# A change to a kernel

A Trainium2 kernel in raw Bass. Each change is traced through the code before it is run; then its result is given, and at the end why.

## The inputs

From the reference program:

~~~python
D_MODEL = 1024
BATCH = 1
SEQ = 512
DEPTH = 1
DEC_BATCH = 8
DEC_SEQ = 1
PAST_LEN = 1024
PAGE_SIZE = 128
MIX_WIDTH = D_MODEL
MLA_WIDTH = D_MODEL // 2
POOL_WIDTH = MIX_WIDTH - MLA_WIDTH
MLA_HEADS = 4
V_HEAD = MLA_WIDTH // MLA_HEADS
QK_NOPE = 128
QK_ROPE = 64
Q_LORA = 384
KV_LORA = 256
MLA_SCALE = (QK_NOPE + QK_ROPE) ** -0.5
Q_BLOCK = 128
POOL_WINDOWS = (2, 4, 8, 16)
POOL_GROUPS = len(POOL_WINDOWS)
POOL_GROUP_W = POOL_WIDTH // POOL_GROUPS
POOL_STATE = max(POOL_WINDOWS) - 1
N_MEM = 256
MEM_HEADS = 4
MEM_HEAD_DIM = D_MODEL // MEM_HEADS
MEM_SCALE = MEM_HEAD_DIM ** -0.5
D_FF = -(-8 * D_MODEL // (3 * 256)) * 256
IN_WIDTH = Q_LORA + KV_LORA + QK_ROPE + POOL_WIDTH
ROPE_THETA = 10000.0
EPS = 1e-6
kernel_name = "hymba_mla_pool_memxattn_step"
~~~

The reference program's inputs, by name, type and shape:

~~~text
x_prompt: float32 [1, 512, 1024]
x_sample: float32 [8, 1, 1024]
mem_prompt: float32 [1, 256, 1024]
cache_kv_latent: float32 [1, 80, 128, 256]
cache_k_rope: float32 [1, 80, 128, 64]
cache_pool: float32 [1, 8, 15, 512]
cache_mem_k: float32 [1, 8, 256, 4, 256]
cache_mem_v: float32 [1, 8, 256, 4, 256]
page_table: int32 [8, 8]
norm_mix: float32 [1, 1024]
w_in: float32 [1, 1024, 1216]
q_norm: float32 [1, 384]
w_uq: float32 [1, 384, 768]
kv_norm: float32 [1, 256]
w_uk: float32 [1, 256, 4, 128]
w_uv: float32 [1, 256, 4, 128]
w_pool: float32 [1, 4, 128, 128]
pool_scale: float32 [1, 512]
w_out: float32 [1, 1024, 1024]
norm_x: float32 [1, 1024]
mem_norm: float32 [1, 1024]
w_xq: float32 [1, 1024, 1024]
w_mk: float32 [1, 1024, 1024]
w_mv: float32 [1, 1024, 1024]
w_xo: float32 [1, 1024, 1024]
norm_ffn: float32 [1, 1024]
w_gate: float32 [1, 1024, 2816]
w_up: float32 [1, 1024, 2816]
w_down: float32 [1, 2816, 1024]
norm_final: float32 [1024]
~~~

## The kernel

This version passes the check below. Parts that the changes do not touch are left out, as marked.

~~~python
from contextlib import ExitStack
import numpy as np
import concourse.bass as bass
from concourse import mybir
F32 = mybir.dt.float32
F32R = mybir.dt.float32r
I32 = mybir.dt.int32
U32 = mybir.dt.uint32
ALU = mybir.AluOpType
ACT = mybir.ActivationFunctionType
AX = mybir.AxisListType.X
P = 128
# ... lines 13 to 15 left out
NB = 8
# ... lines 17 to 20 left out
NH = 4
# ... lines 22 to 41 left out
SQ = 32
# ... lines 43 to 86 left out
        self.at = {k: n for n, k in enumerate(keys)}
# ... lines 88 to 92 left out
def bank_order():
# ... lines 94 to 117 left out
    o += [("qls",), ("qd",)]
# ... lines 119 to 280 left out
def build(nc, a, consts, outs):
# ... lines 282 to 285 left out
    with ctx:
# ... lines 287 to 294 left out
        def at(name, shape, dt, offset):
            return nc.alloc_sbuf_tensor_at(name, [P] + shape, dt, offset=offset)
# ... lines 297 to 312 left out
        o_rstd = where["at"]
# ... lines 314 to 359 left out
        wukT = keep("wukT", [NH, KVL])
        o_cq = take(6 * RB)
        cqg_hi = at("cqg_hi", [3, T], F32R, o_cq)
        cqg_lo = at("cqg_lo", [3, T], F32R, o_cq + 3 * RB)
        PB = 10 * P * 4
        PT_hi = [at(f"PT_hi{i}", [10, P], F32R, o) for i, o in enumerate((o_wuk, o_rstd))]
        PT_lo = [at(f"PT_lo{i}", [10, P], F32R, o_wuk + PB * (i + 1)) for i in range(2)]
        o_ring = take(20480)
        x_nat = at("x_nat", [5, D], F32, o_ring)
        up = at("up", [4, NST + T], F32, o_ring)
        ws1 = at("ws1", [NST + T], F32, o_ring + 8576)
        ws2 = at("ws2", [NST + T], F32, o_ring + 10720)
        pm = [at(f"pm{i}", [T], F32, o_ring + 12864 + i * RB) for i in range(2)]
        v_hi = at("v_hi", [4, PW], F32R, o_ring)
        v_lo = at("v_lo", [4, PW], F32R, o_ring + 8192)
        prob = [at(f"prob{i}", [(i + 1) * P], F32, o) for i, o in
                enumerate((o_tmp + 1024, o_tmp + 1536, o_ring + 16384, o_ring + 17920))]
        o_ol = take(4 * RB)
        cq = at("cq", [3, T], F32, o_ol)
        qx = at("qx", [2, T], F32, o_ol)
        krx = at("krx", [T], F32, o_ol + 3 * RB)
        inv_diag = [at(f"inv_diag{i}", [P], F32, o_tmp + o) for i, o in enumerate((0, 512, 3584))] + [perm]
        kn_hi = at("kn_hi", [NH, TP], F32R, b0)
        kn_lo = at("kn_lo", [NH, TP], F32R, b0 + 8192)
        qr = at("qr", [NH, T], F32R, b0 + 16384)
        o_b3 = b0 + 16384 + 4 * RB
        pm_hi = [A_hi[:, 4 + g, :] for g in range(4)]
        pm_lo = [A_lo[:, 4 + g, :] for g in range(4)]
        wuk_raw = at("wuk_raw", [2, NH * NOPE], F32, a0)
        gains = at("gains", [P], F32, a0 + 4096)
        x_sq = at("x_sq", [4, D], F32, a0 + KD * RB)
        x_sq2 = at("x_sq2", [D], F32, a0 + 4 * RB)
        cp_nat = at("cp_nat", [PW], F32, a0 + 4096 + 512)
        c_nat = at("c_nat", [4, KVL], F32, a0 + KD * RB)
        kr_nat = at("kr_nat", [4, RP], F32, a0 + KD * RB + 4096)
        smp_nat = at("smp_nat", [KVL + RP], F32, a0 + KD * RB + 5120)
        us_nat = at("us_nat", [PW], F32, a0)
        ut_nat = at("ut_nat", [PW], F32, a0 + 2048)
# ... lines 398 to 403 stand in the diff
        cp_T = at("cp_T", [4, NB * NST], F32, o_pool)
        copies = at("copies", [P // SQ, P // SQ, SQ], F32, o_pool + TPP * RP * 4)
        CB, RPB = TPP * KVL * 4, TPP * RP * 4
        take(2 * RPB)
        c_at = [g0, g0 + CB, o_ol, o_b3, o_cq, o_ring, o_ring + CB, o_rstd]
        r_at = [g0 + 2 * CB, o_rstd + PB, o_pool + RPB, o_pool, o_cq + CB, o_cq + CB + RPB, o_ring + 2 * CB, o_wuk]
        past_c = [at(f"past_c{b}", [TPP, KVL], F32, c_at[b]) for b in range(NB)]
        past_r = [at(f"past_r{b}", [TPP, RP], F32, r_at[b]) for b in range(NB)]
        turned_c = at("turned_c", [2, TPP, KVL // SQ, SQ], F32, b0)
        turned_r = at("turned_r", [2, TPP, RP // SQ, SQ], F32, b0 + 2 * CB)
        o_s = b0 + 2 * (CB + RPB)
        S = at("S", [TPP, SQ], F32, o_s)
        own_nat = at("own_nat", [KVL], F32, o_s + 1024)
        PT = at("PT", [TPP, NB, NH], F32, o_s + 2048)
        S_part = [at(f"S_part{i}", [TPP * SQ], F32, o_keys + 1024 * i) for i in range(2)]
        o_rows = at("o_rows", [KVL], F32, o_keys + 2048)
        PS = TPP * SQ + NH
        P_pad = at("P_pad", [NB * PS], F32, b0)
        ols_hi = at("ols_hi", [2, NH, NB], F32R, o_s + 3072)
        ols_lo = at("ols_lo", [2, NH, NB], F32R, o_s + 3328)
        qrs = at("qrs", [NB, NH], F32, take(128))
        qs = at("qs", [NH, NB], F32, take(128))
        g_end = where["at"]
        where["at"] = g0
        q_hi = keep("q_hi", [KD, TP], F32R)
        q_lo = keep("q_lo", [KD, TP], F32R)
        m_nat = at("m_nat", [2, D], F32, g0)
        m_sq = at("m_sq", [2, D], F32, g0 + 8192)
        m_diag = at("m_diag", [2, P], F32, o_tmp)
        mT_hi = keep("mT_hi", [KD, NMEM], F32R)
        mT_lo = keep("mT_lo", [KD, NMEM], F32R)
        o_kv = take(3 * 8192)
        kv_at = [o_kv + 8192 * i for i in range(3)] + [a0 + 4 * RB * i for i in range(4)] + [b0 + 16384, g0, g0 + 16384]
        kv_slot = [at(f"kv_slot{i}", [2, D], F32, o) for i, o in enumerate(kv_at)]
        mv_hi = at("mv_hi", [2, 2, MD], F32R, o_kv)
        mv_lo = at("mv_lo", [2, 2, MD], F32R, o_kv + 4096)
        PTc_hi = at("PTc_hi", [2, TP], F32R, o_kv + 8192)
        PTc_lo = at("PTc_lo", [2, TP], F32R, o_kv + 12288)
# ... lines 442 to 446 left out
        q_nat = at("q_nat", [2, MD], F32, o_rstd)
        prod = at("prod", [MD], F32, o_rstd + 6144)
# ... lines 449 to 461 left out
        q_by = [at(f"q_by{i}", [2, MD], F32, o) for i, o in enumerate((o_rstd + 2048, o_rstd + 4096, o_tmp, take(2048)))]
# ... lines 463 to 501 left out
        val = sem("val")
# ... lines 503 to 521 left out
        q_zero = sem("q_zero")
        q_built = sem("q_built")
# ... lines 524 to 530 left out
        inv_placed = sem("inv_placed")
# ... lines 532 to 563 left out
        def pt_parts(i):
            cut = [(0, min(i + 1, 3), slice(i, i + 3 * min(i, 2) + 1, 3))]
            return cut + [(3, 4, slice(7, 8))] if i == 3 else cut
        def gain(row):
            return gT[:, row:row + 1]
        def full(eng, key):
            eng.wait_ge(bank_full[BANK[key] % RING], fill_count[key])
            return bank(key)
# ... lines 572 to 591 left out
        def freed(eng, key):
            if key[0] == "xt":
                copied(eng, key[1])
            elif key[0] in BY_LOW:
                eng.wait_ge(lo, SPLIT[key] + 1)
            elif key[0] in BY_REST:
                eng.wait_ge(rest_lo, REST[key] + 1)
            elif key[0] in BY_VALUE:
                eng.wait_ge(val, VAL[BY_VALUE[key[0]](*key[1:])] + 1)
            elif key[0] == "sc":
                eng.wait_ge(part_set, key[1] + 1)
            elif key[0] == "sx":
                eng.wait_ge(sig_set, 2 * key[1] + 1)
            else:
                eng.wait_ge(bank_free[BANK[key] % RING], free_count[key])
        def frees(ins, key):
            assert key in free_count
            ins.then_inc(bank_free[BANK[key] % RING], 1)
# ... lines 610 to 655 left out
        def used(eng, s):
# ... lines 657 to 662 left out
            elif s >= S_FFN:
                j, i = divmod(s - S_FFN, 2)
                full(eng, ("gu"[i], j, 1))
            elif s >= S_XO:
                full(eng, ("xo", s - S_XO, 1))
            elif s >= S_MEM:
# ... lines 669 to 673 left out
            elif s >= S_XQ:
                full(eng, ("xq", s - S_XQ, 1))
            elif s >= S_OUT:
                full(eng, ("o", OUT_ORDER[s - S_OUT], 1))
            elif S_OUT0 <= s < S_UVS:
                full(eng, ("o", s - S_OUT0, 0))
            elif s >= S_UK:
# ... lines 681 to 701 left out
        def pair_free(eng, q):
            if q >= NPAIR:
                eng.wait_ge(product, q - NPAIR + 1)
            elif PAIR_AT[q] < 6:
# ... lines 706 to 708 left out
        def home_free(eng, s):
# ... lines 710 to 712 left out
            elif s >= SPL:
# ... lines 714 to 742 left out
        def _(sp):
            def load_w(s):
                if S_DOWN <= s < S_DOWN + 2:
                    sp.wait_ge(piece_lo, PIECE["B22", NF - 2] + 1)
                elif S_DOWN + 2 <= s < S_DOWN + 4:
                    sp.wait_ge(piece_lo, PIECE["B22", NF - 1] + 1)
                elif s >= RAW:
# ... lines 750 to 757 left out
            for i in (0, 1):
                half = slice(i * 512, (i + 1) * 512)
# ... lines 760 to 772 left out
            for i in range(NPG):
                rows = slice(i * P // NPG, (i + 1) * P // NPG)
# ... lines 775 to 784 left out
            for s in range(S_OUT + 3, S_XQ + 2):
# ... lines 786 to 789 left out
                elif s < S_OUT + 8:
# ... lines 791 to 797 left out
            for i in range(2, len(MEM_TILES) + 2):
# ... lines 799 to 805 left out
                elif i in (9, 10, 11):
                    spent(sp, 8, 1)
                    load_kv(NB + i - 8)
                elif i in (12, 13):
                    full(sp, ("cs", 1, 1))
                    load_kv(NB + i - 8)
                elif i in (14, 15):
                    sp.wait_ge(v_used, i - 13)
                    load_kv(NB + i - 8)
            def load_b(j):
                if j == J0 + 1:
                    sp.wait_ge(w_lo, 2 * S_DOWN)
                elif j > J0 + 1:
# ... lines 819 to 841 left out
        def _(gp):
# ... lines 843 to 849 left out
            def squares(norm, src, chunks, at_, acc=acc, sq=sq):
                prev = {"nkv": None, "nq": "nkv", "nx": "nq", "nf": "nx"}[norm]
                chunks = list(chunks)
                for c in chunks:
                    for f in (0, 1):
# ... lines 855 to 861 left out
                        else:
                            step(gp.tensor_tensor(sq[:, :], x, x, ALU.mult))
                            ins = gp.tensor_tensor(acc[:, c0:c1], acc[:, c0:c1], sq[:, :], ALU.add)
# ... lines 865 to 877 left out
            gp.memset(q_diag[:, :], 0.0).then_inc(q_zero, 1)
            gp.wait_ge(q_zero, 1)
            gp.memset(place[:, :], 0.0).then_inc(q_zero, 1)
            gp.wait_ge(q_zero, 2)
            squares("nkv", "ckv", range(2), lambda c: cT[:, c, :])
            gp.wait_ge(ids_in, 16 * NPG)
            gp.wait_ge(rope_in, 16 * 3)
            gp.tensor_scalar(row_ids[:, :], page_ids[:, :], float(PAGE // TPP), row_in_page[:, 0:1],
                             ALU.mult, ALU.add).then_inc(rows_known, 1)
            gp.wait_ge(rows_known, 1)
            for n, g in enumerate((3, 2, 1, 0)):
                gp.wait_ge(val, VAL["up", g, 1] + 1)
                win, width = WINDOWS[g], NST + T
                src, made = up[:, g, :], pm[n % 2]
                for lvl in range(g + 1):
                    d = 1 << lvl
                    dst = (ws1, ws2)[(g - lvl) % 2]
                    step(gp.tensor_tensor(dst[:, 2 * d - 1:width], src[:, 2 * d - 1:width], src[:, d - 1:width - d], ALU.add))
                    src = dst
                x, ws = up[:, g, NST:width], ws1[:, NST:width]
                first, last = slice(0, win - 1), slice(TP, T)
                few, sample = sq[:, 0:win - 1], sq[:, 16:16 + NB]
                if n == 0:
                    gp.wait_ge(old_set, 4)
                if n >= 2:
                    gp.wait_ge(lo, SPLIT["pm", g + 2] + 1)
                step(gp.tensor_scalar(made[:, :], x[:, :], -float(win), 0.0, ALU.mult, ALU.add))
                step(gp.tensor_scalar(few, ws[:, first], float(win), 0.0, ALU.mult, ALU.add))
                step(gp.tensor_tensor(few, few, rcnt[:, g, first], ALU.mult))
                step(gp.tensor_tensor(sample, ps_[:, g, :], x[:, last], ALU.add))
                step(gp.tensor_tensor(made[:, first], made[:, first], few, ALU.add))
                step(gp.tensor_tensor(made[:, last], made[:, last], sample, ALU.add))
                gp.tensor_tensor(made[:, win - 1:TP], made[:, win - 1:TP], ws[:, win - 1:TP], ALU.add).then_inc(pm_made, 1)
                gp.wait_ge(pm_made, n + 1)
            squares("nq", "cq", range(KQ), lambda c: cq[:, c, :])
            c_rows = a["cache_kv_latent"][0].rearrange("n (p j) r -> (n p) (j r)", j=TPP)
            r_rows = a["cache_k_rope"][0].rearrange("n (p j) r -> (n p) (j r)", j=TPP)
            def gather(b):
                if b == 0:
                    full(gp, ("qd",))
                    gp.wait_ge(own_set, 2)
                    gp.wait_ge(val, VAL["sprod",] + 1)
                elif b == 2:
                    gp.wait_ge(lo, SPLIT["qr", 1, 1] + 1)
                elif b == 3:
                    full(gp, ("in", 9, 1))
                elif b == 4:
                    gp.wait_ge(pv_done, NH)
                elif b >= 5:
                    gp.wait_ge(val, VAL["turned", b - 4] + 1)
                for dst, src in ((past_c[b], c_rows), (past_r[b], r_rows)):
                    n = src.shape[1]
                    gp.indirect_dma_start(dst.rearrange("p j r -> p (j r)") , None, src[:, :],
                                          bass.IndirectOffsetOnAxis(row_ids[:, :][:, b:b + 1], 0)).then_inc(c_in[b], 16)
            for n, (h, i) in enumerate(units()):
                gp.wait_ge(val, VAL["rs", h, i] + 1)
                if h:
                    full(gp, ("pt", h - 1, i))
                elif i < 2:
                    own_value = VAL["qr", 1, 1] + 1
                    gp.wait_ge(val, own_value)
                elif i == 2:
                    gp.wait_ge(rest_left, REST["v", 3] + 1)
                else:
                    full(gp, ("rotq", 1, 1))
# ... lines 943 to 948 stand in the diff
            gp.memset(P_pad[:, :], 0.0).then_inc(pad_set, 1)
            gp.wait_ge(past_mixed, 1)
            gp.wait_ge(val, VAL["memn",] + 1)
            for t in (0, 1):
                gp.tensor_scalar(m_diag[:, t, :], ident[:, :], mem_ss[:, 2 + t:3 + t], 0.0, ALU.mult, ALU.add).then_inc(mem_placed, 1)
            gp.wait_ge(val, VAL["xo1", OUT_ORDER[-1], 1] + 1)
            squares("nx", "xo1", range(KD), lambda c: xT[:, c, :], accx, sqx)
            for g, halves in enumerate(SPREADS):
                if g == 3:
                    full(gp, ("ssq", "nx"))
                    gp.memset(Pv_pad[:, :], 0.0).then_inc(vpad_set, 1)
                for i, members in enumerate(halves):
                    n = 2 * g + i
                    for h, _ in members:
                        gp.wait_ge(q_out[h], 16)
                    if n >= QBUF:
                        gp.wait_ge(q_spent, n - QBUF + 1)
                    (h0, b0_), (h1, b1_) = members[0], members[-1]
                    rows = q_rows[h0:h0 + 1, b0_:b1_ + 1, :] if h0 == h1 else q_rows[h0:h1 + 1, b0_:b0_ + 1, :]
                    gp.dma_start(q_by[n % QBUF][:, 0:len(members), :], rows.rearrange("h b d -> (h b) d").unsqueeze(0)
                                 .to_broadcast([P, len(members), MD])).then_inc(q_in[n % QBUF], 16)
            squares("nf", "xo2", range(KD), lambda c: xT[:, c, :])
        @block.scalar
        def _(act):
            splits = [0]
            def split_w(s):
                if s >= NSLOT:
                    return
                raw_loaded(act, s)
                home_free(act, s)
                for c0, c1 in pieces(s):
                    act.activation(whi[:, home(s), c0:c1], raw(s)[:, c0:c1], ACT.Copy).then_inc(w_hi, 1)
            def high(key, dst, src, scale=1.0):
                assert SPLIT[key] == splits[0], key
                splits[0] += 1
                act.activation(dst, src, ACT.Copy, scale=scale).then_inc(hi, 1)
            def after(key):
                act.wait_ge(val, VAL[key] + 1)
            def stage(key, dst, src):
                frees(act.activation(dst, src, ACT.Copy), key)
            def query_rows(h):
# ... lines 990 to 992 left out
                frees(act.activation(q_nat[0:NB, h % 2, :], full(act, ("qt", h))[0:NB, 0:MD], ACT.Copy, scale=rx[0:NB, 4:5]),
                      ("qt", h))
                freed(act, ("qt", h))
# ... lines 996 to 1013 left out
            for c in range(KD):
                if c % 2:
# ... lines 1016 to 1018 left out
                    act.activation(xT[:, c, 0:TP], b, ACT.Copy)
# ... lines 1020 to 1035 left out
            def turned_weights():
                for h in range(NH):
                    frees(act.activation(wukT[:, h, :], full(act, ("wuk", h))[:, 0:KVL], ACT.Copy), ("wuk", h))
                act.wait_ge(consts_in, 32)
                act.activation(copies[:, :, :, :], ident[:, :].rearrange("p (k x) -> p k x", x=SQ).unsqueeze(2)
                               .to_broadcast([P, P // SQ, P // SQ, SQ]), ACT.Copy).then_inc(copies_made, 1)
                act.activation(ident_r[:, :], ident[:, :], ACT.Copy).then_inc(mask_made, 1)
                act.activation(mask_r[:, :], mask[:, :], ACT.Copy, scale=1e-8).then_inc(mask_made, 1)
                act.activation(minus_r[:, :], ident[:, :], ACT.Copy, scale=-1.0).then_inc(mask_made, 1)
# ... lines 1045 to 1052 left out
            def rest_high(key, dst, src):
                assert REST[key] == rests[0]
                rests[0] += 1
                act.activation(dst, src, ACT.Copy).then_inc(rest_hi, 1)
            def rest_low(key, dst, src):
                act.wait_ge(rest_left, REST[key] + 1)
                act.activation(dst, src, ACT.Copy).then_inc(rest_lo, 1)
# ... lines 1060 to 1063 left out
            def query_high(h, f):
                c0, c1 = PROMPT[f]
                b = full(act, ("un", h, f))
                if f:
                    act.activation(qs[:, h, :], b[:, TH - NB:TH], ACT.Copy).then_inc(qs_raw, 1)
# ... lines 1069 to 1079 left out
            def rotary_raw(p):
                for f, (c0, c1) in enumerate(HALF):
                    stage(("ur", p, f), qx[:, p, c0:c1], full(act, ("ur", p, f))[:, 0:TH])
            def rotary_high(g):
                for f, (c0, c1) in enumerate(PROMPT):
                    after(("qr", g, f))
                    act.activation(qr[0:RP, 2 * g, c0:c1], qx[0:RP, g, c0:c1], ACT.Copy)
                    high(("qr", g, f), qr[RP:P, 2 * g + 1, c0:c1], qx[RP:P, g, c0:c1])
            for m in range(10):
# ... lines 1089 to 1105 left out
                if m == 8:
                    gained(0)
                    for t in range(4):
                        stage(("ct", t), c_nat[:, t, :], full(act, ("ct", t))[:, 0:KVL])
                    stage(("kt",), kr_nat[:, :, :], full(act, ("kt",))[:, 0:4 * RP].rearrange("p (t r) -> p t r", t=4))
                    stage(("smp",), smp_nat[0:NB, :], full(act, ("smp",))[0:NB, 0:KVL + RP])
                    pooled(0)
                    freed(act, ("ct", 3))
                    act.dma_start(o_kvp[0, 0].rearrange("(t p) r -> p t r", p=P), c_nat[:, :, :]).then_inc(stored, 16)
                    freed(act, ("kt",))
                    act.dma_start(o_krp[0, 0].rearrange("(t p) r -> p t r", p=P), kr_nat[:, :, :]).then_inc(stored, 16)
                    freed(act, ("smp",))
# ... lines 1118 to 1123 left out
            stage(("us",), us_nat[0:NB, :], full(act, ("us",))[0:NB, :])
            stage(("ut",), ut_nat[0:NST, :], full(act, ("ut",))[0:NST, :])
# ... lines 1126 to 1141 left out
            freed(act, ("us",))
            act.dma_start(o_pools[0, :, NST - 1, :], us_nat[0:NB, :]).then_inc(stored, 16)
            freed(act, ("ut",))
            act.dma_start(o_poolp[0, 0], ut_nat[0:NST, :]).then_inc(stored, 16)
            split_w(S_UV)
            act.wait_ge(stored, 16 * 7)
            query_high(0, 0)
            query_high(0, 1)
            query_low(0, 0)
            query_high(1, 0)
            query_low(0, 1)
            rotary_high(0)
            query_high(1, 1)
            query_low(1, 0)
            split_w(S_OUT0)
            query_high(2, 0)
            query_low(1, 1)
            query_high(2, 1)
            query_low(2, 0)
            rotary_high(1)
            query_high(3, 0)
            query_low(2, 1)
            query_high(3, 1)
            query_low(3, 0)
            split_w(S_OUT0 + 1)
            value_high(0)
            query_low(3, 1)
            for t in range(1, 4):
                value_high(t)
                value_low(t - 1)
            value_low(3)
            us = units()
            def exps(n):
                h, i = us[n]
                b = full(act, ("s", h, i))
                after(("negm", h, i))
                frees(act.activation(prob[i][:, :], b[:, 0:(i + 1) * P], ACT.Exp, bias=stat[:, 1, i:i + 1],
                                     scale=q_scale[:, i:i + 1], accum_out=stat[:, 2, i:i + 1]), ("s", h, i))
            def attended(h):
                act.wait_ge(pv_done, h + 1)
                high(("pv", h), A_hi[:, h, 0:TP], accO)
# ... lines 1183 to 1197 stand in the diff
                *most, (j0, j1, rows) = pt_parts(i)
                for k0, k1, r in most:
                    act.activation(PT_hi[h % 2][:, r, :], turned[:, k0:k1, :], ACT.Copy)
                high(("pt", h, i), PT_hi[h % 2][:, rows, :], turned[:, j0:j1, :])
                if n + 3 < len(us):
# ... lines 1203 to 1209 stand in the diff
            for b in range(NB):
                x = full(act, ("sc", b))
                if b >= 2:
                    act.wait_ge(folded, b - 1)
                act.activation(S_part[b % 2][:, :], x[:, 0:TPP * SQ], ACT.Copy).then_inc(part_set, 1)
                if b in (0, 2):
                    split_w(S_OUT0 + 3 + b // 2)
                if b == 5:
                    split_w(S_OUT0 + 5)
                if b == 6:
                    split_w(S_UVS)
            after(("bias",))
            act.activation(S[:, :, :].rearrange("p j t -> p (j t)"), accS, ACT.Exp, bias=srow[:, 5:6], scale=MLA_SCALE,
                           accum_out=srow[:, 6:7]).then_inc(s_exp, 1)
            act.activation(srow[0:SQ, 8:9], srow[0:SQ, 7:8], ACT.Exp, bias=srow[0:SQ, 5:6], scale=MLA_SCALE).then_inc(s_exp, 1)
            high(("ot",), ols_hi[:, :, :, :], full(act, ("ot",))[:, 0:2 * SQ].rearrange("p (r b h) -> p r h b", r=2, b=NB))
            split_w(S_OUT)
            high(("uvs",), A_hi[:, 0:NH, TP:T], full(act, ("uvs",))[:, 0:NH * NB].rearrange("p (h b) -> p h b", h=NH))
            split_w(S_OUT + 1)
            for n, m in enumerate(OUT_ORDER):
                split_w(S_OUT + n + 2)
                if n == MT_AT - 3:
                    act.wait_ge(mem_in, 32)
                    for t in (0, 1):
                        act.activation(m_sq[:, t, :], m_nat[:, t, :], ACT.Square, accum_out=mem_ss[:, t:t + 1]).then_inc(mem_sq, 1)
                for f, (c0, c1) in enumerate(HALF):
                    after(("xo1", m, f))
                    high(("xo1", m, f), B_hi[:, m, c0:c1], xT[:, m, c0:c1], gain(G_X + m))
                if n == MT_AT - 3:
                    roots("mem", mem_ss[:, 2:4])
                if n == MT_AT:
                    for k in range(4):
                        b = full(act, ("mt", k))
                        act.activation(mT_hi[:, 2 * k, :], b[:, 0:NMEM], ACT.Copy, scale=gain(G_MEM + 2 * k))
                        high(("mt", k), mT_hi[:, 2 * k + 1, :], b[:, NMEM:2 * NMEM], gain(G_MEM + 2 * k + 1))
            for m in range(KD):
                split_w(S_XQ + m + 2)
                if m == 0:
# ... lines 1248 to 1265 left out
            def key_tile(j):
                split_next(("mm", j))
                if j >= 4:
                    act.wait_ge(lo, SPLIT["mm", j - 4] + 1)
                    freed(act, ("mn", j // 2 - 2))
                stage(("mm", j), kv_T[:, j % 4, :], full(act, ("mm", j))[:, 0:NMEM])
                freed(act, ("mm", j))
# ... lines 1273 to 1276 left out
            def key_rows(h):
                dst = staged()
                stage(("mn", h), dst, full(act, ("mn", h)).rearrange("p (t c) -> p t c", t=2))
                freed(act, ("mn", h))
                store(o_mk, h)
            def value_tile(h):
# ... lines 1283 to 1287 left out
                act.activation(dst, b, ACT.Copy).then_inc(v_staged, 1)
                if h == 0:
                    spent(act, 7, 1)
                else:
                    freed(act, ("cpv", h - 2, 1)) if h >= 2 else None
# ... lines 1293 to 1295 left out
            def cexps(h):
# ... lines 1297 to 1299 left out
                for ip in (0, 1):
# ... lines 1301 to 1306 left out
                    frees(ins, ("cs", h, ip))
# ... lines 1308 to 1354 left out
            act.activation(co_nat[:, :], accO[:, 0:MD], ACT.Copy).then_inc(co_set, 1)
# ... lines 1356 to 1359 left out
            def piece_high(name, j):
# ... lines 1361 to 1366 left out
                act.activation(pair_hi[PAIR_AT[q % NPAIR]], piece_source(name, j), ACT.Copy).then_inc(piece_hi, 1)
# ... lines 1368 to 1414 left out
            def snapshot(dst, name, j):
                multiplied(act, name, j)
                act.activation(dst, bank(("sx", j))[:, 0:TH], ACT.Copy).then_inc(snap, 1)
# ... lines 1418 to 1480 left out
            for g, ts in enumerate(Y_GROUP):
# ... lines 1482 to 1488 left out
                act.activation(x_rows[:, t, :], x_rows[:, t, :], ACT.Copy, scale=y_rstd[:, t:t + 1]).then_inc(y_act, 1)
# ... lines 1490 to 1493 left out
        def _(dve):
# ... lines 1495 to 1524 left out
            def inverse_rms(norm, width, dst):
                for f, (c0, c1) in enumerate(HALF):
                    b = full(dve, ("ssq", norm, f))
                    value(("ms", norm, f), dve.tensor_scalar(dst[:, c0:c1], b[:, 0:TH], 1.0 / width, EPS, ALU.mult, ALU.add))
                dve.wait_ge(root, ROOTS.index(norm) + 1)
                step(dve.reciprocal(dst[:, :], dst[:, :]))
            def add_residual(key, out_key, m, f):
# ... lines 1532 to 1534 left out
                ins = dve.tensor_tensor(xT[:, m, c0:c1], b[:, 0:TH], xT[:, m, c0:c1], ALU.add)
# ... lines 1536 to 1545 left out
            dve.tensor_reduce(fold[:, :], ident[:, :].rearrange("p (g x) -> p x g", x=SQ), AX, ALU.add).then_inc(fold_set, 1)
# ... lines 1547 to 1573 left out
            dve.tensor_tensor_reduce(x_sq2[:, :], x_nat[:, 2, :], x_nat[:, 2, :], 1.0, 0.0, ALU.mult, ALU.add,
                                     n1[:, 2:3]).then_inc(x_squared, 1)
            dve.wait_ge(x_squared, 5)
            value(("ms", "n1"), dve.tensor_scalar(n1, n1, 1.0 / D, EPS, ALU.mult, ALU.add))
# ... lines 1578 to 1582 left out
            def rope(x, dst, rot_key, f, out_key):
# ... lines 1584 to 1587 left out
                frees(dve.tensor_tensor(tmp[:, 1, :], b[:, 0:TH], rope_s[:, c0:c1], ALU.mult), rot_key)
                freed(dve, rot_key)
                value(out_key, dve.tensor_tensor(dst[:, c0:c1], tmp[:, 0, :], tmp[:, 1, :], ALU.add))
            def evicted(m):
                key = IN_TILES[m]
                for f, (c0, c1) in enumerate(HALF):
                    if key[0] == "cq":
                        dst = cq[:, key[1], c0:c1]
                    elif key[0] == "ckv":
                        dst = cT[:, key[1], c0:c1]
                    elif key[0] == "krx":
# ... lines 1599 to 1611 left out
            for m in range(10):
# ... lines 1613 to 1620 left out
                if m == 3:
                    for g in range(4):
                        win = WINDOWS[g]
                        old = cp_T[:, g, :].rearrange("p (b t) -> p b t", b=NB)[:, :, NST - win + 1:NST]
                        dve.tensor_reduce(ps_[:, g, :], old, AX, ALU.add).then_inc(old_set, 1)
                if m == 4:
# ... lines 1627 to 1635 left out
                    dve.tensor_scalar(n1[0:NB, 4:5], b[0:NB, 4:5], 1.0 / KVL, EPS, ALU.mult, ALU.add).then_inc(n1_set, 1)
                    dve.wait_ge(n1_set, 2)
                    value(("ms", "nkv"), dve.tensor_scalar(n1[:, 0:4], b[:, 0:4], 1.0 / KVL, EPS, ALU.mult, ALU.add))
# ... lines 1639 to 1669 left out
            value(("ms", "nq"), dve.tensor_scalar(rq[:, :], full(dve, ("ssq", "nq"))[:, 0:4 + NB], 1.0 / QL, EPS, ALU.mult, ALU.add))
# ... lines 1671 to 1674 left out
            for g in (0, 1):
                for f in (0, 1):
                    freed(dve, ("ur", g, f))
# ... lines 1678 to 1699 left out
            step(dve.tensor_tensor(cols[:, 0], cols[:, 0], cols[:, 1], ALU.add))
            value(("sprod",), dve.tensor_tensor(cols[:, 0], cols[:, 0], cols[:, 2], ALU.add))
            for r in (0, 1):
                dve.tensor_copy(own_c[:, r], over_heads(cT[:, r, TP:T])).then_inc(own_set, 1)
            dve.wait_ge(q_zero, 2)
# ... lines 1705 to 1713 left out
                value(("negm", h, i), dve.tensor_scalar(stat[:, 1, i:i + 1], stat[:, 0, i:i + 1], q_scale[:, i:i + 1], -1.0,
                                                        ALU.mult, ALU.mult))
            def normalise(n):
                h, i = us[n]
                freed(dve, ("s", h, i))
                value(("rs", h, i), dve.reciprocal(stat[:, 3, i:i + 1], stat[:, 2, i:i + 1]))
            def attended(h):
                dve.wait_ge(pv_done, h + 1)
                low(("pv", h), A_lo[:, h, 0:TP], accO, A_hi[:, h, 0:TP])
            def turn_pages(j0, j1):
                dve.transpose(turned_c[:, 0, j0:j1].rearrange("p j k t -> p (j k t)"),
                              past_c[0][:, j0:j1].rearrange("p j r -> p (j r)"))
            def turn_first(part):
                if part == 0:
                    dve.wait_ge(c_in[0], 32)
                    turn_pages(0, 3)
                elif part == 1:
                    turn_pages(3, 6)
                else:
                    full(dve, ("s", NH - 1, 3))
                    turn_pages(6, 8)
                    value(("turned", 0), dve.transpose(turned_r[:, 0].rearrange("p j k t -> p (j k t)"),
                                                       past_r[0].rearrange("p j r -> p (j r)")))
            maxes(0)
            maxes(1)
            maxes(2)
            normalise(0)
            for n, (h, i) in enumerate(us):
                if n + 1 < len(us):
                    normalise(n + 1)
                if n + 3 < len(us):
                    maxes(n + 3)
                b = full(dve, ("pt", h, i))
                turned = b[:, 0:(i + 1) * P].rearrange("p (j q) -> p j q", j=i + 1)
                *most, (j0, j1, rows) = pt_parts(i)
                dve.wait_ge(hi, SPLIT["pt", h, i] + 1)
                for k0, k1, r in most:
                    rest(PT_lo[h % 2][:, r, :], turned[:, k0:k1, :], PT_hi[h % 2][:, r, :])
# ... lines 1752 to 1758 stand in the diff
                if n == 0:
                    frees(dve.tensor_copy(srow[0:SQ, 7:8], full(dve, ("snew",))[0:SQ, 0:1]), ("snew",))
            attended(NH - 1)
            groups = [slice(SQ * i, SQ * (i + 1)) for i in range(P // SQ)]
            def gather_rows(column):
                for i, g in enumerate(groups):
                    ins = dve.tensor_copy(srow[0:SQ, i:i + 1], srow[g, column:column + 1])
                step(ins)
            def turn(b):
                dve.wait_ge(c_in[b], 32)
                if b >= 2:
                    full(dve, ("sc", b - 2))
                dve.transpose(turned_c[:, b % 2].rearrange("p j k t -> p (j k t)"), past_c[b].rearrange("p j r -> p (j r)"))
                value(("turned", b), dve.transpose(turned_r[:, b % 2].rearrange("p j k t -> p (j k t)"),
                                                   past_r[b].rearrange("p j r -> p (j r)")))
            for b in range(1, NB):
                if b in ADDED:
                    add_residual(("o", ADDED[b], 0), ("xo1", ADDED[b], 0), ADDED[b], 0)
                turn(b)
                if b in (1, 3):
                    split_w(S_OUT0 + 3 + b // 2)
            freed(dve, ("snew",))
            dve.wait_ge(folded, NB)
            step(dve.tensor_reduce(srow[:, 4:5], accS, AX, ALU.max))
            gather_rows(4)
            step(dve.reduce_max(srow[0:SQ, 9:10], srow[0:SQ, 0:4], AX))
            step(dve.tensor_tensor(srow[0:SQ, 9:10], srow[0:SQ, 9:10], srow[0:SQ, 7:8], ALU.max))
            step(dve.tensor_scalar(srow[0:SQ, 10:11], srow[0:SQ, 9:10], -MLA_SCALE, None, ALU.mult))
            for g in groups:
                ins = dve.tensor_copy(srow[g, 5:6], srow[0:SQ, 10:11])
            value(("bias",), ins)
            dve.wait_ge(s_exp, 2)
            value(("own_p",), dve.tensor_scalar(diag[0:SQ, :], ident[0:SQ, 0:SQ], srow[0:SQ, 8:9], None, ALU.mult))
            step(dve.transpose(PT[:, :, :, :].rearrange("p j b h -> p (j b h)"), S[:, :, :].rearrange("p j t -> p (j t)")))
            dve.wait_ge(pad_set, 1)
            pad = P_pad[:, :].rearrange("p (b x) -> p b x", x=PS)[:, :, 0:TPP * SQ].rearrange("p b (j c) -> p b j c", c=SQ)
            value(("spread_p",), dve.tensor_copy(pad[:, :, :, 0:NH], PT[:, :, :, :].rearrange("p j b h -> p b j h")))
            gather_rows(6)
            step(dve.tensor_reduce(srow[0:SQ, 9:10], srow[0:SQ, 0:4], AX, ALU.add))
            step(dve.tensor_tensor(srow[0:SQ, 9:10], srow[0:SQ, 9:10], srow[0:SQ, 8:9], ALU.add))
# ... lines 1799 to 1819 left out
            for n, m in enumerate(OUT_ORDER):
# ... lines 1821 to 1829 left out
                if n == MT_AT - 3:
                    dve.wait_ge(mem_sq, 2)
                    value(("ms", "mem"), dve.tensor_scalar(mem_ss[:, 2:4], mem_ss[:, 0:2], 1.0 / D, EPS, ALU.mult, ALU.add))
# ... lines 1833 to 1842 left out
            def scores_of(g):
                for i, members in enumerate(SPREADS[g]):
                    slot_ = (2 * g + i) % QBUF
                    dve.wait_ge(q_in[slot_], 16 * ((2 * g + i) // QBUF + 1))
                    for n, (h, b) in enumerate(members):
                        keys = cached(dve, b)
                        for m2 in (0, 1):
                            ins = dve.tensor_tensor_reduce(
                                prod[:, :], keys[:, m2, h * MD:(h + 1) * MD], q_by[slot_][:, n, :],
                                1.0, 0.0, ALU.mult, ALU.add, Sc[:, b, m2, h:h + 1])
# ... lines 1853 to 1858 left out
            dve.tensor_reduce(s_acc[:, :], s_sq[:, :, :].rearrange("p c b -> p b c"), AX, ALU.add).then_inc(s_summed, 1)
            for m in range(KD):
                split_w(S_XQ + m + 2)
                if m == 0:
                    b = full(dve, ("ssq", "nxs"))
                    step(dve.memset(rx[:, 4:5], 1.0))
                    value(("ms", "nxs"), dve.tensor_scalar(rx[0:NB, 4:5], b[0:NB, 0:1], 1.0 / D, EPS, ALU.mult, ALU.add))
# ... lines 1866 to 1873 left out
                if m == 6:
                    b = full(dve, ("ssq", "nx"))
                    value(("ms", "nx"), dve.tensor_scalar(rx[:, 0:4], b[:, 0:4], 1.0 / D, EPS, ALU.mult, ALU.add))
# ... lines 1877 to 1900 left out
            def normalised(h):
                for ip in (0, 1):
                    freed(dve, ("cs", h, ip))
# ... lines 1904 to 1922 left out
            frees(dve.reduce_max(top, b[0:NB * NH, 0:P], AX), ("cmxt",))
            freed(dve, ("cmxt",))
# ... lines 1925 to 1930 left out
            frees(dve.tensor_copy(cols[:, 3].rearrange("p b h -> p (b h)"), b[:, 0:NB * NH]), ("cmxb",))
            freed(dve, ("cmxb",))
            value(("cdif",), dve.tensor_tensor(Dc[:, :, :, :], Sc[:, :, :, :], inner(cols[:, 3], 2), ALU.subtract))
            dve.wait_ge(c_exp, 1)
            value(("csum",), dve.tensor_reduce(cols[:, 6], Pcs[:, :, :, :].rearrange("p b j h -> p b h j"), AX, ALU.add))
# ... lines 1936 to 1941 left out
            frees(ins, ("ctot",))
            freed(dve, ("ctot",))
# ... lines 1944 to 1975 left out
            def mixed_corner(j):
                own(("T13", j))
                lows_made("T2", j - 1)
                value(("T2", j), dve.tensor_tensor(t2[:, :], t13[:, WB:2 * WB], raw_block("B11", j), ALU.add))
# ... lines 1980 to 2006 left out
            def token_sum(i):
                a11, a12, a21, a22 = (xg[:, k0:k0 + 4, c0:c1] for c0, c1 in HALF for k0 in (0, 4))
                x, y, op = {1: (a21, a22, ALU.add), 2: (S_sum[:, 0], a11, ALU.subtract),
# ... lines 2010 to 2016 left out
            def scaled_up(j, f):
                c0, c1 = HALF[f]
                b = full(dve, ("u", j, f))
                frees(dve.tensor_tensor(upv[j % 2][:, c0:c1], b[:, 0:TH], rstd[:, c0:c1], ALU.mult), ("u", j, f))
# ... lines 2021 to 2025 left out
            for j in range(J0):
# ... lines 2027 to 2063 left out
                for f in (0, 1):
                    freed(dve, ("u", j, f))
# ... lines 2066 to 2068 left out
            def second_up(j):
                dve.wait_ge(snap, 3 * (j - J0) + 3)
                u = upv[j % 2][:, TH:T]
                value(("u1", j), dve.tensor_tensor(u, bank(("sy", j))[:, 0:TH], u, ALU.add))
            def first_up(j):
                multiplied(dve, "B22", j)
                u = upv[j % 2][:, 0:TH]
                value(("u0", j), dve.tensor_tensor(u, bank(("sy", j))[:, 0:TH], u, ALU.add))
            def first_gate(j):
                multiplied(dve, "B21", j)
                g = gate[j % 2][:, 0:TH]
                value(("g0", j), dve.tensor_tensor(g, bank(("sz", j))[:, 0:TH], g, ALU.add))
# ... lines 2081 to 2148 left out
            for g, ts in enumerate(Y_GROUP):
# ... lines 2150 to 2152 left out
                step(dve.tensor_reduce(r, y_ss[:, ts[0]:ts[-1] + 1, :], AX, ALU.add))
                value(("ms", "nz", g), dve.tensor_scalar(r, r, 1.0 / D, EPS, ALU.mult, ALU.add))
# ... lines 2155 to 2168 left out
        def _(pe):
            uses, order = [0], bank_order()
            def out(key):
# ... lines 2172 to 2174 left out
                if n >= RING:
                    freed(pe, order[n - RING])
# ... lines 2177 to 2356 left out
            def rotated(g):
                for f, (c0, c1) in enumerate(HALF):
                    freed(pe, ("ur", g, f))
# ... lines 2360 to 2389 left out
            for h in range(NH):
                freed(pe, ("wuk", h))
# ... lines 2392 to 2398 left out
            b = out(("qd",))
# ... lines 2400 to 2411 left out
            filled(ins, ("qd",))
            def scores(h, i):
                if i == 0:
                    pe.wait_ge(rest_lo, REST["un", h, 1] + 1)
                q, n = slice(i * P, (i + 1) * P), (i + 1) * P
# ... lines 2417 to 2446 left out
                for k in chunks:
                    ins = mm3(b_first[:, 0:TH], w(S_OUT0, k), (A_hi[:, k, 0:TH], A_lo[:, k, 0:TH]), k == 4, k == NH - 1)
                return ins
            for n, (h, i) in enumerate(us):
                b = out(("pt", h, i))
                pe.wait_ge(inv_placed, n + 1)
                for j in range(i + 1):
                    ins = pe.matmul(b[:, j * P:(j + 1) * P], prob[i][:, j * P:(j + 1) * P], inv_diag[i][:, :], start=True, stop=True)
                filled(ins, ("pt", h, i))
                if n + 4 < len(us):
                    scores(*us[n + 4])
                if i == 0 and h:
                    values(h - 1)
                if n == len(us) - 3:
                    weights(S_OUT0)
                    b_first = out(("o", 0, 0))
                    first_out(range(4, KD))
                elif n > len(us) - 3:
                    split(("pv", n - len(us) + 3))
                    first_out(((0, 1), (2,))[n - len(us) + 2])
            values(NH - 1)
            b = out(("own",))
            pe.wait_ge(own_set, 2)
            for r in (0, 1):
                ins = pe.transpose(b[0:SQ, r * P:(r + 1) * P], own_c[:, r].rearrange("p b h -> p (b h)"), ident[:, :])
            filled(ins, ("own",))
            def past_scores(b):
                bank = out(("sc", b))
                after(("turned", b))
                for k in range(NK):
                    strip = slice(k % 4 * SQ, (k % 4 + 1) * SQ)
                    x = turned_c[:, b % 2, :, k, :] if k < KVL // SQ else turned_r[:, b % 2, :, k - KVL // SQ, :]
                    c = (k * NB + b) * G16
                    ins = pe.matmul(bank[strip, 0:TPP * SQ].rearrange("p (j t) -> p j t", j=TPP), q_diag[:, c:c + SQ], x,
                                    start=(k < 4), stop=(k + 4 >= NK), skip_group_check=True)
                filled(ins, ("sc", b))
            def fold_scores(b):
                pe.wait_ge(part_set, b + 1)
# ... lines 2485 to 2492 stand in the diff
            A = lambda c0, c1: [(A_hi[:, k, c0:c1], A_lo[:, k, c0:c1]) for k in range(KD)]
            def out_first(m):
# ... lines 2495 to 2501 stand in the diff
                    fold_scores(b - 1)
            fold_scores(NB - 1)
            out_first(4)
            after(("own_p",))
            freed(pe, ("own",))
            pe.matmul(accO[0:SQ, 0:KVL], diag[0:SQ, :], own_nat[0:SQ, :], start=True, stop=False, skip_group_check=True)
            after(("spread_p",))
            for b in range(NB):
                for j in range(TPP):
                    c = b * TPP * SQ + j * SQ
                    strip = slice(j % 4 * SQ, (j % 4 + 1) * SQ)
                    ins = pe.matmul(accO[strip, 0:KVL], P_pad[:, c:c + SQ], past_c[b][:, j, :],
                                    start=(b == 0 and 0 < j < 4), stop=(b == NB - 1 and j >= 4), skip_group_check=True)
            ins.then_inc(past_mixed, 1)
            weights(S_OUT0 + 5)
            b5 = out(("o", 5, 0))
            def last_first(k0, k1):
                for k in range(k0, k1):
                    ins = mm3(b5[:, 0:TH], w(S_OUT0 + 5, k), (A_hi[:, k, 0:TH], A_lo[:, k, 0:TH]), k == 0, k == KD - 1)
                return ins
            last_first(0, 4)
            b = out(("ot",))
            after(("rows",))
            for r in (0, 1):
                ins = pe.matmul(b[:, r * SQ:(r + 1) * SQ], o_rows[:, r * P:(r + 1) * P], fold[:, :], start=True, stop=True)
            filled(ins, ("ot",))
            filled(last_first(4, KD), ("o", 5, 0))
            split(("ot",))
            weights(S_UVS)
            b = out(("uvs",))
            for h in range(NH):
                for r in (0, 1):
                    ins = mm3(b[:, h * NB:(h + 1) * NB], w(S_UVS, r, h * P), (ols_hi[:, r, h, :], ols_lo[:, r, h, :]), r == 0, r == 1)
            filled(ins, ("uvs",))
            B = lambda c0, c1: [(B_hi[:, k, c0:c1], B_lo[:, k, c0:c1]) for k in range(KD)]
            for n, m in enumerate(OUT_ORDER):
                weights(S_OUT + n)
                for f, (c0, c1) in enumerate(HALF):
# ... lines 2540 to 2581 left out
            def key_rows(h):
                b = out(("mn", h))
                for i in (0, 1):
                    freed(pe, ("mm", 2 * h + i))
# ... lines 2586 to 2589 left out
            def value_tile(h):
                b = out(("mv", h))
                for i in (0, 1):
                    s = S_MEM + MEM_TILES.index(("mv", h, i))
                    weights(s)
                    for t in (0, 1):
                        rows = slice(t * P, (t + 1) * P)
# ... lines 2597 to 2606 left out
            def mem_scores(h):
                split(("mm", 2 * h + 1))
                for ip in (0, 1):
                    b = out(("cs", h, ip))
                    for i in (0, 1):
                        q = slice((2 * ip + i) * P, (2 * ip + i + 1) * P)
# ... lines 2613 to 2624 left out
            def mixed(h):
                split(("cpt", h, 1))
                split(("mv", h))
                for dc in (0, 1):
                    b = out(("cpv", h, dc))
                    for mb in (0, 1):
                        c = slice(dc * P, (dc + 1) * P)
# ... lines 2632 to 2726 left out
            def mul(b, name, j, left, first):
# ... lines 2728 to 2731 left out
                for k in range(4):
                    c = slice(k * P, (k + 1) * P)
# ... lines 2734 to 2801 left out
            for f, (c0, c1) in enumerate(HALF):
                b = out(("d", KD - 1, f))
                for part, (k0, k1) in enumerate(DPART):
# ... lines 2805 to 2811 left out
                    elif f == 0 and part == 1:
# ... lines 2813 to 2815 left out
                    elif f == 1 and part == 0:
# ... lines 2817 to 2863 left out
~~~

## The check

Each version is built for the chip and then run in the instruction-level simulator with its race detector on. The run must end, and the outputs must be finite and agree with the reference within bounds. A version can fail by a data race, a semaphore race, a deadlock, NaN or inf, wrong values, a read of memory that it has not written, or a refusal by the build. The simulator fills memory that was never written with NaN and refuses most reads of bytes that still belong to an earlier tile.

## Change 1, to the kernel above

~~~diff
--- before.py
+++ after.py
@@ -398,6 +398,7 @@
         NK = (KVL + RP) // SQ
         G16 = (P // SQ) * NH
         q_diag = keep("q_diag", [NK * NB * G16 + G16])
+        qd_rows = at("qd_rows", [NK * NB * NH], F32, o_rstd + PB)
         q_diag_by = q_diag[:, 0:NK * NB * G16].rearrange("p (x i h) -> p x i h", i=P // SQ, h=NH)
         place = keep("place", [P + SQ])
         o_pool = where["at"]
@@ -943,6 +944,14 @@
                 gp.tensor_scalar(inv_diag[i][:, :], ident[:, :], stat[:, 3, i:i + 1], 0.0, ALU.mult, ALU.add).then_inc(inv_placed, 1)
                 if n in (2, 4, 6, 8):
                     gather(n // 2 - 1)
+                if n == 1:
+                    freed(gp, ("qd",))
+                    gp.wait_ge(inv_placed, 2)
+                    for k in range(P // SQ):
+                        group = slice(SQ * k, SQ * (k + 1))
+                        gp.tensor_scalar(q_diag_by[group, :, k, :], qd_rows[group, :].rearrange("p (x h) -> p x h", h=NH), 1.0, 0.0,
+                                         ALU.mult, ALU.add).then_inc(q_built, 1)
+                        gp.wait_ge(q_built, k + 1)
             for b in range(4, NB):
                 gather(b)
             full(gp, ("sc", NB - 1))
@@ -1183,15 +1192,7 @@
             exps(0)
             exps(1)
             exps(2)
-            x = full(act, ("qd",))
-            act.wait_ge(q_zero, 1)
-            for i in range(P // SQ):
-                group = slice(SQ * i, SQ * (i + 1))
-                ins = act.activation(q_diag_by[group, :, i, :], x[group, 0:NK * NB * NH].rearrange("p (x h) -> p x h", h=NH), ACT.Copy)
-                if i < P // SQ - 1:
-                    ins.then_inc(q_built, 1)
-                else:
-                    frees(ins, ("qd",))
+            stage(("qd",), qd_rows[:, :], full(act, ("qd",))[:, 0:NK * NB * NH])
             for n, (h, i) in enumerate(us):
                 b = full(act, ("pt", h, i))
                 turned = b[:, 0:(i + 1) * P].rearrange("p (j q) -> p j q", j=i + 1)
@@ -1203,7 +1204,7 @@
                     exps(n + 3)
                 if i == 1 and h:
                     attended(h - 1)
-                if n == 1:
+                if n == 4:
                     split_w(S_OUT0 + 2)
             attended(NH - 1)
             stage(("own",), own_nat[0:SQ, :], full(act, ("own",))[0:SQ, 0:KVL])
@@ -1752,7 +1753,7 @@
                 low(("pt", h, i), PT_lo[h % 2][:, rows, :], turned[:, j0:j1, :], PT_hi[h % 2][:, rows, :])
                 if i == 1 and h:
                     attended(h - 1)
-                if n == 1:
+                if n == 4:
                     split_w(S_OUT0 + 2)
                 if n >= len(us) - 3:
                     turn_first(n - len(us) + 3)
@@ -2485,8 +2486,8 @@
                 c = SQ - NH - NH * b
                 pe.matmul(accS, place[:, c:c + P], S_part[b % 2][:, :], start=(b == 0), stop=(b == NB - 1),
                           skip_group_check=True).then_inc(folded, 1)
-            pe.wait_ge(q_built, P // SQ - 1)
-            freed(pe, ("qd",))
+            pe.wait_ge(q_built, P // SQ)
+            past_scores(0)
             split(("pv", NH - 1))
             pe.wait_ge(fold_set, 2)
             filled(first_out((3,)), ("o", 0, 0))
@@ -2495,7 +2496,8 @@
                 weights(S_OUT0 + m)
                 tile(("o", m, 0), S_OUT0 + m, A(0, TH))
             for b in range(NB):
-                past_scores(b)
+                if b:
+                    past_scores(b)
                 if b < 3:
                     out_first(b + 1)
                 if b:
~~~

### Trace

1. Hunks in order.
 - Adds `qd_rows`, `[P, 320]` F32, at `o_rstd + PB`. NK = (256+64)/32 = 10, so 10·8·4 = 320 words = 1280 bytes.
 - GpSimd at n == 1: waits `freed(gp, ("qd",))` and `inv_placed` 2, then four `tensor_scalar` from `qd_rows` into `q_diag_by`, each with `q_built` +1 and a wait.
 - ScalarE: four activations into `q_diag_by` become one `stage(("qd",), ...)` into `qd_rows`; its `q_zero` wait goes.
 - ScalarE and VectorE: `split_w(S_OUT0 + 2)` moves from n == 1 to n == 4.
 - PE: `q_built` threshold goes from 3 to 4, `freed(pe, ("qd",))` goes, and `past_scores(0)` is issued before `split(("pv", NH - 1))` and the last `first_out`.
 - The loop skips `past_scores(0)`.

2. Bytes under `qd_rows`. PB = 10·128·4 = 5120, so it covers `o_rstd`+5120 to +6400. `PT_hi[1]` covers +0 to +5120 and ends exactly at its start. `past_r[1]` starts at `o_rstd + PB` with 8·64·4 = 2048 bytes, a true overlap. `past_c[7]` at `o_rstd` (8192 bytes) also overlaps. `q_nat`, `prod` and `q_by` come in the later memory-attention phase.

3. Can `gather(1)` overwrite `qd_rows` before it is read? `gather(n // 2 - 1)` gives b = 0 at n = 2, b = 1 at n = 4. GpSimd reads `qd_rows` at n = 1 and waits `q_built` 1, 2, 3, 4 after each read. The DMA for b = 1 is issued by the same sequencer after the wait on 4. Closed by `gp.wait_ge(q_built, k + 1)`. `gather(7)` is later still.

4. Can the ScalarE write hit an older tenant still being read? The stage follows `exps(2)`, which waits `after(("negm", h, i))`. `val` is VectorE's running count, and negm(0,2) is numbered after `VAL["qr", 1, 1]` and `("sprod",)`, so the rope reads that feed those values are complete. The tables' own addresses and the tenants of +5120 are in lines left out. Printed evidence that the region is dead around here: `gather(1)` writes it with no wait of its own for b == 1, only the waits met by n = 4. The window from n about 0 to n = 4 cannot be settled for an unseen GpSimd or PE reader. Printed GpSimd work between is `inv_diag` from `ident` and `stat`, the four new copies out of `qd_rows`, and `gather(0)`. PE's printed reads there are `prob`, `inv_diag` and those of the scores. No printed conflict.

5. Write then read of `qd_rows`. `stage` does `frees(act.activation(dst, src, ACT.Copy), key)`, so the increment is attached to the producing instruction. GpSimd waits `freed(gp, ("qd",))`. "qd" is not in a printed special branch; the removed code used `frees(ins, ("qd",))` and `freed(pe, ("qd",))`, hence the `bank_free` branch. One free before, one free now, so later counts for that bank stay. All 128 partitions and 320 columns are written, the same PSUM columns that four group reads took before. Closed.

6. Legality of the GpSimd copy. GpSimd cannot touch PSUM, as the Trainium skill's PSUM page states; source and destination are both SBUF. Shapes: `q_diag_by[group, :, k, :]` is [32, 80, 4]; `qd_rows[group, :]` with h = 4 is [32, 80, 4]. Groups start at 0, 32, 64, 96. Times 1.0 plus 0.0 keeps the value. Names: `o_rstd`, `PB`, `NK` are defined above the new line.

7. Zeros beneath the diagonal. Does removing ScalarE's `q_zero` wait expose the memset? The writer is now GpSimd, which itself ran `gp.memset(q_diag...)` and `gp.wait_ge(q_zero, 1)`, then 2, far earlier. The Trainium skill's GPSIMD page warns that consecutive Pool instructions are not a barrier between cores; here a completion wait stands between, so that is closed too. PE's view of the zeros follows from that wait and then `q_built`.

8. `q_built`: four increments, one engine, each awaited before the next. PE waits `P // SQ` = 4. k = 0 gives 1, k = 1 gives 2, k = 3 gives 4. Only complete construction meets the wait, so no ambiguous increment exists. The removed `freed(pe, ("qd",))` ordered the fourth ScalarE write; the fourth is now counted in `q_built`. PSUM reuse of the qd bank is still guarded in `out` by `freed(pe, order[n - RING])`.

9. Does GpSimd's stall at n == 1 close a cycle? It waits on ScalarE's stage, which needs `exps(0..2)` and `full(qd)`. PE does `filled(ins, ("qd",))` before any score. negm 0, 1, 2 come from `maxes(0..2)`, before VectorE's unit loop. None needs `inv_placed` 3 or a gather. `inv_placed` 2 is GpSimd's own and already issued. The first unit's `inv_diag` has been placed, so PE's pt(0,0) goes on. No cycle.

10. `split_w(S_OUT0 + 2)` at n == 4. Could VectorE wait on ScalarE crosswise? ScalarE at n = 4 does pt(1,0), `exps(7)`, split. `exps(7)` needs negm 7 from `maxes(7)`, at VectorE n = 4 before its own split. VectorE's `normalise(5)` needs `exps(5)`, done in ScalarE n = 2. `attended(0)` is at n = 5 on both, after the split. Order among slots is kept: +1 is split before, +3 in the past-page loop. The first PE use is `out_first(2)`, far later; `weights(S_OUT0)` at n = 13 needs an earlier slot. The load side may wait longer for a raw slot, but the printed unit loop needs no later load before n = 4. `raw_loaded` and `home_free` still guard both buffers; their bodies are partly left out.

11. PE order of banks. `out` walks `bank_order()`, which is unchanged. Old sequence: own, then `first_out((3,))` with the bank already taken at n = 13, then sc 0. New: own, sc 0, `first_out((3,))`, then o 1. `first_out` and `filled` call no `out`, so the sequence of keys is the same.

12. Does sc 0 need a bank that the still-open ("o", 0, 0) holds? Going back from sc 0: own, pt15, pt14, o(0,0), pt13, pt12. The o bank would be required only if RING were 4. RING is on a line left out. If RING were 6, say, it would be pt12, freed by `low`. Under that value no wait on o(0,0) occurs; its partial sum is in another bank, so `first_mm` of sc 0 clears nothing there.

13. Deadlock at `after(("turned", 0))`, now met before `split(("pv", 3))`. VectorE reaches `turn_first(2)` at n = 15 after `full(s(3,3))` and pt(3,3), both filled by PE earlier. It also needs `c_in[0]` 32 from `gather(0)` at GpSimd n = 2, whose waits (qd, `own_set`, sprod) come early. Then `attended(3)` follows on VectorE with `pv_done` 4 already issued by `values(NH - 1)`. `own` needs nothing from o(0,0). No cycle.

14. Remaining: `past_scores(0)` reads `turned_c[0]` and `turned_r[0]`; slot 0 is rewritten by `turn(2)` only after `full(dve, ("sc", 0))`. ScalarE takes sc 0 after `stage(("own",))`. `if b:` skips exactly the moved call, so sc 0 is issued once, and `fold_scores(0)` still follows at b = 1 after `part_set` 1.

15. Weighing. No fault follows from printed lines. The riskiest new access is `qd_rows` over `past_r[1]`, closed by GpSimd's wait on `q_built` 4 before `gather(1)`. Residual doubts are an unseen tenant at `o_rstd`+5120 and the value of RING. The forecast is a pass.

Verdict before the run: it passes the check (chance of passing: 84 in 100).

### Result

The version passed the check. It also gave the right result on a Trainium2 chip.

## Why change 1 passed

A near version failed with a data race:

~~~text
RaceCondition: Serialization hazard (Pool instruction with Q7 core 2 reading SBUF partitions 32-47 then Pool instruction with Q7 core 0 reading SBUF partitions 32-47): the earlier instruction is Pool instruction #69 and engine Pool is only synchronized with Pool instructions through #66 when the current instruction issues; two Q7 cores both reading, or both writing, the same 16 SBUF partitions at the same time can corrupt data and hang the Pool engine (seen on trn2 hardware). Make the Pool engine wait for the earlier instruction's completion before it issues the current one.
Earlier instruction:
[cut]
~~~

From that version to this one:

~~~diff
--- before.py
+++ after.py
@@ -919,6 +919,4 @@
                     gp.wait_ge(own_set, 2)
                     gp.wait_ge(val, VAL["sprod",] + 1)
-                elif b == 1:
-                    gp.wait_ge(q_built, P // SQ)
                 elif b == 2:
                     gp.wait_ge(lo, SPLIT["qr", 1, 1] + 1)
@@ -947,10 +945,12 @@
                 if n in (2, 4, 6, 8):
                     gather(n // 2 - 1)
-                if n == 0:
+                if n == 1:
                     freed(gp, ("qd",))
-                if n < P // SQ:
-                    group = slice(SQ * n, SQ * (n + 1))
-                    gp.tensor_scalar(q_diag_by[group, :, n, :], qd_rows[group, :].rearrange("p (x h) -> p x h", h=NH), 1.0, 0.0,
-                                     ALU.mult, ALU.add).then_inc(q_built, 1)
+                    gp.wait_ge(inv_placed, 2)
+                    for k in range(P // SQ):
+                        group = slice(SQ * k, SQ * (k + 1))
+                        gp.tensor_scalar(q_diag_by[group, :, k, :], qd_rows[group, :].rearrange("p (x h) -> p x h", h=NH), 1.0, 0.0,
+                                         ALU.mult, ALU.add).then_inc(q_built, 1)
+                        gp.wait_ge(q_built, k + 1)
             for b in range(4, NB):
                 gather(b)
~~~

The place most easily broken is Pool running instructions of different start partition back to back. The settled rule is that Q7 cores are counted from the operand's start partition. In the full-width `inv_diag` instruction core 2 therefore serves partitions 32-47, while in the copy of `qd_rows[group, :]` starting at 32 core 0 does. By the message, two cores reading the same 16 partitions at once can corrupt data and hang Pool. The GPSIMD page adds that consecutive Pool instructions are no barrier between cores.

The near version issued one group per unit, `if n < P // SQ:`, after that unit's `inv_diag` (at n = 2 with `gather(0)` between), with no wait on the completion of that `inv_diag`. Its message gives core 2, then core 0, both reading 32-47. The pair is likely `inv_diag` at n = 1 followed by group 1, since group 0 starts at partition 0 and shares the full-width core map.

Here `gp.wait_ge(inv_placed, 2)` stands before all four groups; at n = 1 exactly two `inv_placed` increments exist, so both full-width instructions are complete. `gp.wait_ge(q_built, k + 1)` follows each group. Its last wait, for 4, also shields the full-width `inv_diag` at n = 2 from the group starting at 96. The same wait finishes all reads of `qd_rows` before `gather(1)` overwrites those bytes at n = 4.

The trace in hindsight. The forecast was right. Steps 3 and 8 found the `q_built` wait after every group and used it for byte reuse and counting. The deciding hazard was not tested: step 6 listed starts 0, 32, 64, 96 without the shifted core map, step 7 applied the Q7 warning only to the memset, and step 9 saw `inv_placed` 2 only as a possible deadlock. Step 15 accordingly ranked `past_r[1]` as the main risk.

Step 4 left an unseen tenant at `o_rstd`+5120 open, step 10 left slot-loading bodies open, and step 12 tried only 4 and 6 for RING. The pass shows that none of these made the check fail; it does not give RING's value.

To carry over. When a change puts Pool instructions with a different start partition beside full-width ones, recompute which core serves each 16 partitions and look for a completion wait on both sides of the new block, even where the instructions only read in common partitions.
